# A change to a kernel

A Trainium2 kernel in raw Bass. Each change is traced through the code before it is run; then its result is given, and at the end why.

## The inputs

From the reference program:

~~~python
D_MODEL = 1024
BATCH = 1
SEQ = 256
DEPTH = 2
HGRN_HEADS = 4
HGRN_HEAD_DIM = 128
HGRN_WIDTH = HGRN_HEADS * HGRN_HEAD_DIM
HGRN_CHUNK = 64
SB_HEADS = 8
SB_HEAD_DIM = 64
SB_WIDTH = SB_HEADS * SB_HEAD_DIM
SB_BLOCK = 128
FFN_DIM = 3584
N_EXPERTS = 8
TOP_K = 2
RMS_EPS = 1e-6
IN_WIDTH = 4 * HGRN_WIDTH + 3 * SB_WIDTH + 2 * D_MODEL
GRID_W = 64
CTX_LEN = 256
HEAD_DIM = 64
MIX_WIDTH = D_MODEL
GROUP_WIDTH = MIX_WIDTH // 2
N_Q_HEADS = GROUP_WIDTH // HEAD_DIM
N_KV_HEADS = N_Q_HEADS // 4
KV_WIDTH = N_KV_HEADS * HEAD_DIM
HYENA_WIDTH = GROUP_WIDTH
HYENA_ORDER = 2
HYENA_SHORT_CONV = 3
HYENA_EMB = 33
HYENA_HIDDEN = 64
HYENA_DECAY_TARGET = 1e-2
HYENA_SHORT_DECAY_PCT = 0.3
HYENA_LONG_DECAY_PCT = 1.5
Q_BLOCK = 128
WINDOW = 128
NA_ROWS = 8
NA_COLS = 16
ROPE_THETA = 10000.0
EPS = 1e-6
NEG_INF = -1e30
N_EVEN = (DEPTH + 1) // 2
N_ODD = DEPTH // 2
EVEN_SPLITS = (GROUP_WIDTH, KV_WIDTH, KV_WIDTH, (HYENA_ORDER + 1) * HYENA_WIDTH, GROUP_WIDTH, HYENA_WIDTH)
def setup_inputs(seed=0):
    out = dict(first_inputs(seed))
    for name, value in second_inputs(seed + 1).items():
        if name != "x":
            out[name + "_2"] = value
    return out
def setup_inputs(seed=0):
    import zlib
    import numpy as np
    out = dict(_drawn_inputs(seed))
    spreads = {}
    factors = {'hgrn_lb_logits': 2.962,
     'hgrn_out_norm': 2.982,
     'glob_q_norm_2': 8.0,
     'glob_k_norm_2': 8.0,
     'hy_conv_b_2': 2.693,
     'win_q_norm_2': 8.0,
     'win_k_norm_2': 8.0,
     'win_sink_2': 8.0,
     'nat_q_norm_2': 8.0,
     'nat_k_norm_2': 8.0,
     'nat_rpb_2': 38.292}
    for name, (base, spread) in spreads.items():
        noise = np.random.default_rng([zlib.crc32(name.encode()), seed]).standard_normal(out[name].shape)
        drawn = base * np.exp(spread * noise) if base else spread * noise
        out[name] = jnp.asarray(drawn.astype(out[name].dtype))
    for name, factor in factors.items():
        out[name] = (out[name] * factor).astype(out[name].dtype)
    return out
~~~

## The kernel

This version passes the check below. Parts that the changes do not touch are left out, as marked.

~~~python
from contextlib import ExitStack
import numpy as np
import concourse.bass as bass
from concourse import mybir
F32 = mybir.dt.float32
F32R = mybir.dt.float32r
BF16 = mybir.dt.bfloat16
I32 = mybir.dt.int32
ACT = mybir.ActivationFunctionType
ALU = mybir.AluOpType
AX = mybir.AxisListType
P = 128
D = 1024
KD = D // P
S = 256
F = 3584
E = 8
PW = 2048
RING = 6
# ... lines 20 to 24 left out
IN2 = 13
ADA = 12
OUTP = 4
# ... lines 28 to 32 left out
PANELS = BLOCK1 + 2 * LAYER2
# ... lines 34 to 36 left out
C_Q, C_K, C_V, C_HU, C_G, C_HG = 0, 4, 5, 6, 18, 22
# ... lines 38 to 93 left out
def two_blocks(nc, panels, x_in, ctx_in, consts_in, small_in, dft_in, decay_in, pos_in, w1_in, w2_in, w3_in,
               skip_in, rpb_in, out):
    stack = ExitStack()
    with stack:
# ... lines 98 to 100 left out
        def sem(name):
            if name not in sems:
                sems[name] = stack.enter_context(nc.semaphore(name))
            return sems[name]
        seen = {}
        def nth(eng, name, k=1):
            key = (eng.engine, name)
            seen[key] = seen.get(key, 0) + k
            return seen[key]
        ring = sb("ring", RING * PW)
        at_ring = nc.sbuf_base - 4 * RING * PW
# ... lines 112 to 114 left out
        at_hT = nc.sbuf_base
        hT = sb("hT", KD * 512)
        at_proj = nc.sbuf_base
# ... lines 118 to 120 left out
        at_arena = nc.sbuf_base
        arena = sb("arena", 9728)
# ... lines 123 to 133 left out
        def over(name, at, first, words):
            return nc.alloc_sbuf_tensor_at(name, [P, words], F32R, offset=at + 4 * first)[:, :]
        W_high = over("W_high", at_proj, 0, SPLIT * PW)
        W_low = over("W_low", at_proj, SPLIT * PW, SPLIT * PW)
        h_high = over("h_high", at_yT, 0, KD * S)
        h_low = over("h_low", at_yT, KD * S, KD * S)
        xe_parts = over("xe_parts", at_hT, 0, 4 * KD * P)
        M_high = over("M_high", at_proj, 0, RING * PW)
        hid_high = over("hid_high", at_arena, 2048, 1024)
        hid_low = over("hid_low", at_arena, 3072, 1024)
        P_high = over("P_high", at_arena, 0, 4 * PW)
        ring_low = over("ring_low", at_ring, 0, RING * PW)
        h_parts = over("h_parts", at_hT, 0, KD * 512).rearrange("p (k n) -> p k n", k=KD)
        y_parts = over("y_parts", at_yT, 0, KD * 512).rearrange("p (k n) -> p k n", k=KD)
        B_high = (over("B_high_0", at_cT, 0, PW), over("B_high_1", at_proj, 22 * 512, PW),
                  over("B_high_2", at_yT, 2048, PW))
        N_high = (over("N_high_even", at_arena, 6144, PW), over("N_high_odd", at_proj, 22 * 512, PW))
        def wide_high(p, a, b):
            at = (1, 3, 0)[p % 3] * PW
            return P_high[:, at + a:at + b]
# ... lines 154 to 165 left out
        def moe_high(p, a, b):
            s = p % RING
            return M_high[:, s * PW + a:s * PW + b]
# ... lines 169 to 171 left out
        def wide_low(p, a, b):
            s = p % RING
            return ring_low[:, s * PW + a:s * PW + b]
        h3 = hT[:, :].rearrange("p (k n) -> p k n", k=KD)
        y3 = yT[:, :].rearrange("p (k n) -> p k n", k=KD)
        x3 = xT[:, :].rearrange("p (k n) -> p k n", k=KD)
        c3 = cT[:, :].rearrange("p (k n) -> p k n", k=KD)
        ones1 = cst[:, K_ONE:K_ONE + 1]
        eps1 = cst[:, K_EPS:K_EPS + 1]
        ADA_BANK = (1, 6)
        def ada(layer, a, b):
            return ada_both[:, 48 * layer + a:48 * layer + b]
        ADA_ROWS = (8704, 4096)
# ... lines 185 to 190 stand in the diff
            return ps[:, b:b + n, :].rearrange("p b n -> p (b n)")
        def slot(p, a, b):
            s = p % RING
            return ring[:, s * PW + a:s * PW + b]
        def qk_chunks(layer):
            if layer == 0:
                return [(C_Q + c, 512, 0, True) for c in range(4)] + [(C_K, 512, 1, True)]
# ... lines 198 to 258 left out
        LANDED = [sem(f"panel_landed_{s}") for s in range(RING)]
        DONE = sem("panels_multiplied")
        def split(t, p, a, b):
            s = p % SPLIT
            return t[:, s * PW + a:s * PW + b]
        @block.sync
        def _(sp):
            def load(p, s):
                sp.dma_start(ring[:, s * PW:(s + 1) * PW], panels[bass.ds(p, 1), :, :].rearrange("a p n -> p (a n)")) \
                  .then_inc(LANDED[s], 16)
            sp.dma_start(xT[:, :], x_in).then_inc(sem("inputs_landed"), 16)
            sp.dma_start(sml[:, :], small_in).then_inc(sem("inputs_landed"), 16)
# ... lines 271 to 284 stand in the diff
            def mm(o, w, m, start, stop, skip=False):
                return nc.tensor.matmul(o, w, m, start=start, stop=stop, skip_group_check=skip)
            def landed(p, rounds=0):
                pe.wait_ge(LANDED[p % RING], 16 * (p // RING + 1) + rounds * 16)
            def take():
                p = at[0]
                at[0] += 1
                landed(p)
                return p
            def panel_T(p, b, n, rhs):
                for m in range(2):
                    o = bank(b)[:, m * 256:m * 256 + n] if n <= 256 else bank(b + m)
                    for k in range(KD):
                        last = mm(o, slot(p, k * 256 + m * P, k * 256 + (m + 1) * P), rhs(k), k == 0, k == KD - 1)
# ... lines 299 to 321 left out
            def mm3(o, w, m, start, stop, skip=False):
                mm(o, w[0], m[0], start, False, skip)
                mm(o, w[0], m[1], False, False, skip)
                return mm(o, w[1], m[0], False, stop, skip)
            def W1(q, a, b):
                return wide_high(q, a, b), wide_low(q, a, b)
            def parts(t, k, a=0, b=S):
                return t[:, k, S + a:S + b], t[:, k, a:b]
            def take_split():
                p = at[0]
                at[0] += 1
                pe.wait_ge(sem("wide_panel_split"), nth(pe, "wide_panel_split"))
                return p
            def project1(layer):
# ... lines 336 to 338 left out
                for i in range(IN1):
# ... lines 340 to 342 left out
                    high = proj_high(i)
                    W = lambda a, b: (high[:, a:b], wide_low(q, a, b))
                    for k, m in ([(k, m) for k in range(KD) for m in range(2)] if i == 0 else
# ... lines 346 to 352 left out
                        if i == 0:
                            last = mm3(bank(5)[:, m * S:(m + 1) * S], w, x, False, k == KD - 1, True)
                        else:
                            last = mm3(bank(5 + i % 3)[:, m * S:(m + 1) * S], w, x, k == 0, k == KD - 1)
                    last.then_inc(DONE, 1)
# ... lines 358 to 467 left out
            def mix_out(layer):
                pe.wait_ge(sem("y_parts_ready"), nth(pe, "y_parts_ready", 3))
                for j in range(2):
                    if j:
                        pe.wait_ge(sem("proj_copied"), IN1 * (layer + 1))
                    for br in range(2):
# ... lines 474 to 479 left out
                        last.then_inc(DONE, 1)
# ... lines 481 to 493 left out
                w_out(0, q0, 4, KD).then_inc(DONE, 1)
                w_out(1, q1, 4, KD).then_inc(DONE, 1)
                mean_square(0, MEAN_BANK[1])
                for j in range(2, OUTP):
                    w_out(j, take_split(), 0, KD).then_inc(DONE, 1)
                    mean_square(j - 1, MEAN_BANK[1])
                mean_square(3, MEAN_BANK[1])
            def every_expert(p0):
                hb = [arena[:, 1024:1536], arena[:, 1536:2048]]
                def up(p, f, r):
                    landed(p, r)
                    landed(p + 1, r)
                    for j in range(2):
                        for m in range(2):
                            for k in range(KD):
# ... lines 509 to 511 left out
                                if j == 1 and m == 1 and k % 4 == 3:
                                    last.then_inc(DONE, 1)
                def down(p, f, r, count):
# ... lines 515 to 521 left out
                    last.then_inc(DONE, 1)
# ... lines 523 to 543 left out
            def dense_layer(p0):
                def up(p, b, count):
# ... lines 546 to 551 left out
                    last.then_inc(DONE, 1)
                def down(p, f, count, hidden):
# ... lines 554 to 561 left out
                    last.then_inc(DONE, 1)
# ... lines 563 to 570 left out
                last.then_inc(DONE, 1)
# ... lines 572 to 622 left out
            def compact_experts(p0):
# ... lines 624 to 643 left out
                def up(ex, s, first, i):
# ... lines 645 to 651 left out
                    last.then_inc(DONE, 1)
# ... lines 653 to 658 left out
                def down(s, i):
# ... lines 660 to 669 left out
                    last.then_inc(DONE, 1)
# ... lines 671 to 722 left out
            def conditioning(layer, first, last_p):
                for p in range(first, last_p):
# ... lines 725 to 729 left out
                    last.then_inc(DONE, 1)
# ... lines 731 to 781 left out
            def project2(layer):
# ... lines 783 to 802 left out
                for p in range(IN2):
                    q = at[0]
                    at[0] += 1
                    pe.wait_ge(sem("wide_panel_split"), nth(pe, "wide_panel_split"))
                    W2 = lambda a, b: (N_high[p % 2][:, a:b], wide_low(q, a, b))
# ... lines 808 to 812 left out
                    if layer == 1 and p == 0:
                        for k in range(KD):
                            pe.wait_ge(sem("h_mod_split"), nth(pe, "h_mod_split"))
                            for m in range(2):
                                last = mm3(bank(b + m)[:, 0:n], W2(k * 256 + m * P, k * 256 + (m + 1) * P),
                                           X(k, 0, n), k == 0, k == KD - 1)
                        last.then_inc(DONE, 1)
# ... lines 820 to 822 left out
                    if layer == 1 and p in (7, 8):
                        for tb in range(4):
                            for k in range(KD):
                                last = mm3(bank(b, 2)[:, tb * S:(tb + 1) * S], X(k, tb * P, (tb + 1) * P),
                                           W2(k * 256, (k + 1) * 256), k == 0, k == KD - 1)
                    elif p == 2:
                        for k in range(KD):
                            mm3(bank(b), W2(k * 256, k * 256 + P), X(k, 0, 512), k == 0, k == KD - 1)
                        for tb in range(4):
                            for k in range(KD):
                                last = mm3(bank(b + 1)[:, tb * P:(tb + 1) * P], X(k, tb * P, (tb + 1) * P),
                                           W2(k * 256 + P, (k + 1) * 256), k == 0, k == KD - 1)
                    else:
                        for m in range(2):
                            for k in range(KD):
                                last = mm3(bank(b + m)[:, 0:n], W2(k * 256 + m * P, k * 256 + (m + 1) * P),
                                           X(k, 0, n), k == 0, k == KD - 1)
                    last.then_inc(DONE, 1)
# ... lines 841 to 849 left out
            def hyena():
                nat = yT[:, :]
                for j in range(8):
# ... lines 853 to 857 left out
                    for c in range(4):
                        last = nc.tensor.transpose(bank(j % 2)[:, c * P:(c + 1) * P],
                                                   proj[:, (C_HU + part * 4 + c) * 512 + tb * P:][:, 0:P], K(K_ID))
# ... lines 861 to 897 left out
            def attend(layer):
# ... lines 899 to 901 left out
                for i in range(n + 3):
                    if i < n:
# ... lines 904 to 911 left out
                        last.then_inc(sem("scores_ready"), 1)
# ... lines 913 to 919 left out
                    if i >= 3:
# ... lines 921 to 923 left out
                        if j >= 2:
                            pe.wait_ge(sem("o_gated"), nth(pe, "o_gated"))
                        o = bank(4 + j % 2)[u["half"] * 64:u["half"] * 64 + 64, 0:P]
                        nch = u["keys"] // P
                        for c in range(nch):
                            last = mm(o, u["v"](c), probsT(j)[:, c * P:(c + 1) * P], c == 0, c == nch - 1)
                        last.then_inc(sem("o_ready"), 1)
                pe.wait_ge(sem("o_gated"), nth(pe, "o_gated", 2))
                nth(pe, "probs_scaled_exp", 2)
            def out2(layer):
# ... lines 934 to 948 stand in the diff
                if layer == 0:
                    mean_square_both(3)
            pv_count = [0]
            qk_done = [0]
            pe.wait_ge(sem("cond_ready"), nth(pe, "cond_ready"))
            conditioning(0, 0, 2)
            for j in range(4):
                mean_square(j, MEAN_BANK[0])
            hyena_filters()
            for layer in range(2):
# ... lines 959 to 962 left out
                out2(layer)
        @block.scalar
        def _(act):
# ... lines 966 to 970 left out
            def f(o, i, fn, **kw):
                return nc.scalar.activation(o, i, fn, **kw)
            panel = [0]
            def multiplied(k):
                panel[0] += k
                act.wait_ge(DONE, panel[0])
# ... lines 977 to 983 left out
            def square_both(j):
                act.wait_ge(sem("both_part"), nth(act, "both_part"))
                c = slice(2 * j, 2 * j + 2)
                f(h3[:, c, 0:S], x3[:, c, :], ACT.Square)
                f(h3[:, c, S:512], c3[:, c, :], ACT.Square).then_inc(sem("pair_squared"), 1)
# ... lines 989 to 996 left out
            def wide_part(p):
                act.wait_ge(LANDED[p % RING], 16 * (p // RING + 1))
                if p > 2:
                    act.wait_ge(DONE, p - 2)
                f(wide_high(p, 0, PW), ring[:, (p % RING) * PW:(p % RING + 1) * PW], ACT.Copy) \
                    .then_inc(sem("wide_panel_high"), 1)
            def half_parts(j):
                f(h_parts[:, 4 * j:4 * j + 4, S:512], h3[:, 4 * j:4 * j + 4, 0:S], ACT.Copy) \
                    .then_inc(sem("h_parts_high"), 1)
            def proj_part(p0, i):
# ... lines 1007 to 1010 left out
                act.wait_ge(LANDED[q % RING], 16 * (q // RING + 1))
                if i > 2:
                    act.wait_ge(DONE, q - 2)
                f(proj_high(i), ring[:, (q % RING) * PW:(q % RING + 1) * PW], ACT.Copy) \
                    .then_inc(sem("wide_panel_high"), 1)
            def project1(layer):
                prelude, level, hgrn_square, hgrn_root = hgrn(layer)
                y_high, stick_log, stick_exp = stick()
                p0 = panel[0]
                for k in range(KD):
                    act.wait_ge(sem("h_ready"), nth(act, "h_ready"))
                    f(h_parts[:, k, S:512], h3[:, k, 0:S], ACT.Copy).then_inc(sem("h_parts_high"), 1)
                proj_part(p0, 1)
                proj_part(p0, 2)
                for i in range(IN1):
                    multiplied(1)
                    p = PANEL_AT[i]
                    f(proj[:, p * 512:(p + 1) * 512], bank(5 + i % 3), ACT.Copy,
# ... lines 1029 to 1048 left out
                    elif t == 8:
                        act.wait_ge(sem("level_scores_ready"), nth(act, "level_scores_ready", 9))
                        f(arena[:, 8192:8704], bank(4), ACT.Copy).then_inc(sem("cross_copied"), 1)
# ... lines 1052 to 1057 left out
                    elif t == 11:
                        act.wait_ge(sem("hgrn_done"), nth(act, "hgrn_done"))
                        f(y_parts[:, 0:4, S:512], y3[:, 0:4, 0:S], ACT.Copy).then_inc(sem("y_parts_high"), 1)
# ... lines 1061 to 1064 left out
                    elif t == 15:
                        y_high(0)
# ... lines 1067 to 1069 left out
                    elif t == 18:
                        y_high(1)
# ... lines 1072 to 1115 left out
            def stick():
                def y_high(g):
                    act.wait_ge(sem("stick_o_ready"), nth(act, "stick_o_ready"))
                    f(y_parts[:, 4 + 2 * g:6 + 2 * g, S:512], bank(4).rearrange("p (c n) -> p c n", c=2),
                      ACT.Copy).then_inc(sem("y_parts_high"), 1)
# ... lines 1121 to 1131 left out
            def every_expert(p0):
                sg = [arena[:, 0:512], arena[:, 512:1024]]
                def silu(p, f_, more):
                    act.wait_ge(DONE, more + (p + 1))
# ... lines 1136 to 1141 left out
            def high_part(p, before, rounds):
                act.wait_ge(LANDED[p % RING], rounds * 16 + 16 * (p // RING + 1))
                act.wait_ge(DONE, before + (p - 2))
                f(split(W_high, p, 0, PW), ring[:, (p % RING) * PW:(p % RING + 1) * PW], ACT.Copy) \
                    .then_inc(sem("panel_high"), 1)
            def silu_and_high(p0, e, before, n, src, made):
                sg = [arena[:, 0:n], arena[:, 512:512 + n]]
                eF, eR = e * FFN, e * (FFN // RING)
                def silu(p, f_, more):
                    act.wait_ge(DONE, more + (p + 1))
                    f(sg[f_ % 2], bank(f_ % 2)[:, 0:n], ACT.Silu).then_inc(sem("gate_activated"), 1)
                def hidden(f_, count):
                    act.wait_ge(sem(made), count)
                    a = (f_ % 2) * 512
                    f(hid_high[:, a:a + n], src(f_), ACT.Copy).then_inc(sem("hidden_high"), 1)
# ... lines 1157 to 1169 left out
            def dense_layer(p0):
                for k in range(KD):
                    act.wait_ge(sem("h_ready"), nth(act, "h_ready"))
                    f(h_high[:, k * S:(k + 1) * S], h3[:, k, 0:S], ACT.Copy).then_inc(sem("h_high_ready"), 1)
# ... lines 1174 to 1176 left out
            def compact_experts(p0):
                sg = [arena[:, 0:256], arena[:, 512:768]]
                def high(p, i=0):
                    q = p0 + p
                    act.wait_ge(LANDED[q % RING], i * 16 + 16 * (q // RING + 1))
                    f(moe_high(q, 0, PW), ring[:, (q % RING) * PW:(q % RING + 1) * PW], ACT.Copy) \
                        .then_inc(sem("moe_panel_high"), 1)
                def hidden_high(s, i):
                    act.wait_ge(sem("moe_turned"), i * 2 + (s + 1))
                    a = (s % 2) * 512
                    f(hid_high[:, a:a + S], bank(2 + s % 2)[:, 0:S], ACT.Copy).then_inc(sem("moe_hidden_high"), 1)
                def tokens_high(ex):
                    act.wait_ge(sem("tokens_gathered"), ex + 1)
                    f(xe_high(ex), bank(6, 2), ACT.Copy).then_inc(sem("tokens_high"), 1)
                def rows(ex):
                    act.wait_ge(DONE, p0 + first_of(ex * FSTEP + FSTEP) + (3 if ex < E - 1 else 1))
                    f(yS, bank(4, 2), ACT.Copy).then_inc(sem("rows_copied"), 1)
                def step(ex, fs, i=0):
# ... lines 1195 to 1205 left out
                    act.wait_ge(DONE, i * 6 + (p0 + first_of(s) + 2))
# ... lines 1207 to 1223 left out
            for layer in range(2):
# ... lines 1225 to 1243 left out
                else:
# ... lines 1245 to 1252 left out
                    f(hN, bank(0, 4), ACT.Copy).then_inc(sem("h_tokens_copied"), 1)
                    act.wait_ge(sem("slot_weights_ready"), nth(act, "slot_weights_ready"))
                    f(G[:, S:], bank(4, 4), ACT.Copy).then_inc(sem("slot_weights_copied"), 1)
# ... lines 1256 to 1274 left out
            def conditioning_rows(layer):
                b = ADA_BANK[layer]
                for r in range(3):
                    o = arena[32 * r:32 * r + 2, ADA_ROWS[layer]:ADA_ROWS[layer] + 1024].rearrange("p (b n) -> p b n", b=2)
                    f(o, ps[32 * r:32 * r + 2, b:b + 2, :], ACT.Copy).then_inc(sem("ada_rows_copied"), 1)
            def modulated_high(layer):
                for k, s in ([(k, s) for k in range(KD) for s in range(2)] if layer == 0 else
                             [(k, s) for s in range(2) for k in range(KD)]):
                    act.wait_ge(sem("h_scaled"), nth(act, "h_scaled"))
                    f(y_parts[:, k, s * S:(s + 1) * S], h3[:, k, s * S:(s + 1) * S], ACT.Identity,
                      bias=ada(layer, 2 * k + s, 2 * k + s + 1)).then_inc(sem("h_mod_high"), 1)
            def hyena_filters():
                norm_squares()
                for _ in range(2):
                    act.wait_ge(sem("filter_phase_ready"), nth(act, "filter_phase_ready"))
                    src = proj[0:64, 2944:3200]
                    dst = proj[0:64, 2304:2560] if _ == 0 else proj[0:64, 2560:2816]
                    f(dst, src, ACT.Sin).then_inc(sem("filter_hidden_ready"), 1)
                for o in range(2):
# ... lines 1294 to 1297 left out
                    if o == 0:
                        norm_root(512)
                        act.wait_ge(DONE, panel[0])
                        conditioning_rows(0)
                        modulated_high(0)
                    else:
                        narrow_part(panel[0], 0)
                        act.wait_ge(sem("filter_spectrum_ready"), 2)
                        narrow_part(panel[0], 1)
            def narrow_part(p0, p):
                q = p0 + p
                act.wait_ge(LANDED[q % RING], 16 * (q // RING + 1))
                if p >= 2:
                    act.wait_ge(DONE, q - 1)
                f(N_high[p % 2], ring[:, (q % RING) * PW:(q % RING + 1) * PW], ACT.Copy) \
                    .then_inc(sem("wide_panel_high"), 1)
            def project2(layer):
# ... lines 1315 to 1326 left out
                for p in range(IN2):
                    multiplied(1)
                    if p + 2 < IN2:
                        narrow_part(p0, p + 2)
# ... lines 1331 to 1337 left out
                    f(o, i, ACT.Silu if p >= 9 else ACT.Copy).then_inc(sem("pair_copied"), 1)
# ... lines 1339 to 1341 left out
                    if any(squares[c] == p + 1 for c in range(len(chunks))):
                        act.wait_ge(sem("pair_copied"), IN2 * layer + p + 1)
# ... lines 1344 to 1347 left out
            def hyena():
                nat = yT[:, :]
                for j in range(8):
                    act.wait_ge(sem("natural_ready"), nth(act, "natural_ready"))
                    f(nat[:, j * 512:(j + 1) * 512], bank(j % 2), ACT.Copy).then_inc(sem("natural_copied"), 1)
            def attend(layer):
                us = attention_units(layer)
                n = len(us)
                def turned_copy(j):
# ... lines 1357 to 1360 left out
                    f(probsT(j)[:, 0:kk], bank(2 + j % 2)[:, 0:kk], ACT.Copy).then_inc(sem("probsT_ready"), 1)
                for i in range(n + 2):
                    if i < n:
# ... lines 1364 to 1367 left out
                        if u["kind"] != "plain":
                            act.wait_ge(sem("scores_ready"), nth(act, "scores_ready"))
                            if i >= 2:
                                act.wait_ge(sem("probs_scaled_exp"), exps[0] - 1)
                            f(scores_sb(i)[:, S:512], bank(6 + i % 2)[:, 0:S], ACT.Copy, scale=0.125) \
# ... lines 1373 to 1379 left out
                        else:
                            nth(act, "scores_ready")
                            act.wait_ge(sem("max_ready"), nth(act, "max_ready"))
                            f(pr[:, 0:u["keys"]], bank(i % 2)[:, 0:u["keys"]], ACT.Exp, bias=nm, scale=0.125,
                              accum_out=acc).then_inc(sem("probs_scaled_exp"), 1)
                            if i >= 2:
                                turned_copy(i - 2)
# ... lines 1387 to 1410 stand in the diff
                if layer == 0:
                    hyena()
                    panel[0] += ADA
# ... lines 1414 to 1419 stand in the diff
            act.wait_ge(sem("out_stored"), 16)
        @block.gpsimd
        def _(pool):
            pool.memset(zrow[:, :], 0.0).then_inc(sem("accumulators_free"), 1)
            for layer in range(2):
                k = arena[:, 1024:2048]
                for lv in range(8):
# ... lines 1427 to 1436 left out
            for o in range(2):
# ... lines 1438 to 1444 left out
                pool.tensor_tensor(hm, a[:, :, 0, :], a[:, :, 1, :], ALU.subtract).then_inc(sem("taps_combined"), 1)
        @block.vector
        def _(dve):
# ... lines 1448 to 1454 left out
            def multiplied(k):
                panel[0] += k
                dve.wait_ge(DONE, panel[0])
# ... lines 1458 to 1477 left out
            def project1_low(k):
                dve.wait_ge(sem("h_parts_high"), nth(dve, "h_parts_high"))
                V.tensor_tensor(h_parts[:, k, 0:S], h3[:, k, 0:S], h_parts[:, k, S:512].bitcast(F32),
                                ALU.subtract).then_inc(sem("h_parts_ready"), 1)
            def dense_low(k):
                dve.wait_ge(sem("h_high_ready"), nth(dve, "h_high_ready"))
                V.tensor_tensor(h_low[:, k * S:(k + 1) * S], h3[:, k, 0:S], h_high[:, k * S:(k + 1) * S].bitcast(F32),
                                ALU.subtract).then_inc(sem("h_split"), 1)
            def wide_part(p):
                dve.wait_ge(sem("wide_panel_high"), nth(dve, "wide_panel_high"))
                V.tensor_tensor(wide_low(p, 0, PW), ring[:, (p % RING) * PW:(p % RING + 1) * PW],
                                wide_high(p, 0, PW).bitcast(F32), ALU.subtract).then_inc(sem("wide_panel_split"), 1)
            def half_parts(j):
                dve.wait_ge(sem("h_parts_high"), nth(dve, "h_parts_high"))
                V.tensor_tensor(h_parts[:, 4 * j:4 * j + 4, 0:S], h3[:, 4 * j:4 * j + 4, 0:S],
                                h_parts[:, 4 * j:4 * j + 4, S:512].bitcast(F32), ALU.subtract) \
                    .then_inc(sem("h_parts_ready"), 1)
            def proj_part(p0, i):
# ... lines 1496 to 1500 left out
                V.tensor_tensor(wide_low(q, 0, PW), ring[:, (q % RING) * PW:(q % RING + 1) * PW],
                                proj_high(i).bitcast(F32), ALU.subtract).then_inc(sem("wide_panel_split"), 1)
# ... lines 1503 to 1628 left out
            def stick():
# ... lines 1630 to 1632 left out
                def y_low(part):
                    dve.wait_ge(sem("y_parts_high"), nth(dve, "y_parts_high"))
                    if part == 0:
                        V.tensor_tensor(y_parts[:, 0:4, 0:S], y3[:, 0:4, 0:S], y_parts[:, 0:4, S:512].bitcast(F32),
                                        ALU.subtract).then_inc(sem("y_parts_ready"), 1)
# ... lines 1638 to 1681 left out
            def low_part(p, count):
                dve.wait_ge(sem("panel_high"), count)
                V.tensor_tensor(split(W_low, p, 0, PW), ring[:, (p % RING) * PW:(p % RING + 1) * PW],
                                split(W_high, p, 0, PW).bitcast(F32), ALU.subtract).then_inc(sem("panel_split"), 1)
            def hidden_and_low(p0, more, first, before, n, src):
                sg = [arena[:, 0:n], arena[:, 512:512 + n]]
                hb = [arena[:, 1024:1024 + n], arena[:, 1536:1536 + n]]
                def hidden(p, f, more, count):
                    dve.wait_ge(DONE, more + (p + 2))
# ... lines 1691 to 1713 left out
            def dense_layer(p0):
# ... lines 1715 to 1717 left out
                dve.wait_ge(DONE, p0 + FFN)
# ... lines 1719 to 1790 left out
            def compact_experts(p0):
                sg = [arena[:, 0:256], arena[:, 512:768]]
                hb = [arena[:, 1024:1280], arena[:, 1536:1792]]
                def low(p, i=0):
                    q = p0 + p
                    dve.wait_ge(sem("moe_panel_high"), i * 6 + (p + 1))
                    V.tensor_tensor(wide_low(q, 0, PW), ring[:, (q % RING) * PW:(q % RING + 1) * PW],
                                    moe_high(q, 0, PW).bitcast(F32), ALU.subtract).then_inc(sem("moe_split"), 1)
                def hidden_low(s, i):
                    dve.wait_ge(sem("moe_hidden_high"), i * 2 + (s + 1))
                    a = (s % 2) * 512
                    V.tensor_tensor(hid_low[:, a:a + S], bank(2 + s % 2)[:, 0:S], hid_high[:, a:a + S].bitcast(F32),
                                    ALU.subtract).then_inc(sem("moe_hidden_split"), 1)
# ... lines 1804 to 1844 left out
            def every_expert(p0):
                sg = [arena[:, 0:512], arena[:, 512:1024]]
                hb = [arena[:, 1024:1536], arena[:, 1536:2048]]
                def gated(p, f, more, count):
                    dve.wait_ge(DONE, more + (p + 2))
# ... lines 1850 to 1868 left out
                with dve.Fori(0, E - 1) as e:
                    steps(e)
                    gated(p0 + 41, 0, e * FFN, e * FSTEP + (FSTEP + 1))
                    dve.wait_ge(DONE, e * FFN + (p0 + 44))
                    weigh(e)
                steps(E - 1)
                dve.wait_ge(DONE, p0 + E * FFN)
# ... lines 1876 to 1957 left out
            def modulated_low(layer, k, s):
                dve.wait_ge(sem("h_mod_high"), nth(dve, "h_mod_high"))
                a = slice(s * S, (s + 1) * S)
                V.scalar_tensor_tensor(h_parts[:, k, a], h3[:, k, a], ada(layer, 2 * k + s, 2 * k + s + 1),
                                       y_parts[:, k, a].bitcast(F32), ALU.add, ALU.subtract) \
                    .then_inc(sem("h_mod_split"), 1)
            def project2(layer):
                p0 = panel[0]
                if layer:
                    dve.wait_ge(sem("root_ready"), nth(dve, "root_ready"))
                    for s, src in enumerate((x3, c3)):
                        r = rstd[:, s * S:(s + 1) * S]
                        step(V.reciprocal(r, r))
                        for k in range(KD):
                            V.scalar_tensor_tensor(h3[:, k, s * S:(s + 1) * S], src[:, k, :],
# ... lines 1973 to 1979 left out
                for p in range(IN2):
                    if p + 2 < IN2:
                        narrow_part(p0, p + 2)
# ... lines 1983 to 1993 left out
                dve.wait_ge(sem("pair_copied"), IN2 * (layer + 1))
                if layer == 0:
                    announce("short_conv_done")
            def short_conv(j):
                hu = proj[:, (C_HU + j) * 512:(C_HU + j + 1) * 512]
                t = arena[:, 8192 + (j % 2) * 512:8704 + (j % 2) * 512]
                src, dst = (a.rearrange("p (s t) -> p s t", s=2) for a in (hu, t))
                w = lambda n: sml[:, S_CW + 3 * j + n:S_CW + 3 * j + n + 1]
                step(V.tensor_scalar(dst, src, w(1), sml[:, S_CB + j:S_CB + j + 1], ALU.mult, ALU.add))
                step(V.scalar_tensor_tensor(dst[:, :, 1:S], src[:, :, 0:S - 1], w(0), dst[:, :, 1:S],
                                            ALU.mult, ALU.add))
                step(V.scalar_tensor_tensor(dst[:, :, 0:S - 1], src[:, :, 1:S], w(2), dst[:, :, 0:S - 1],
                                            ALU.mult, ALU.add))
                step(V.tensor_copy(hu, t))
            def narrow_part(p0, p):
                q = p0 + p
                dve.wait_ge(sem("wide_panel_high"), nth(dve, "wide_panel_high"))
                V.tensor_tensor(wide_low(q, 0, PW), ring[:, (q % RING) * PW:(q % RING + 1) * PW],
                                N_high[p % 2].bitcast(F32), ALU.subtract).then_inc(sem("wide_panel_split"), 1)
# ... lines 2013 to 2028 left out
            def hyena():
                dve.wait_ge(sem("natural_copied"), nth(dve, "natural_copied", 8))
                nat = yT[:, :]
                for o in range(2):
                    for s in range(2):
                        dve.wait_ge(sem("z_spectrum_ready"), nth(dve, "z_spectrum_ready"))
                        Y = hT[:, s * 2048:(s + 1) * 2048]
                        for m in range(2):
# ... lines 2037 to 2042 left out
                            step(V.tensor_tensor(re, re, t0, ALU.subtract))
# ... lines 2044 to 2052 left out
                        else:
                            p2 = proj[:, (C_HU + 8) * 512:(C_HU + 12) * 512].rearrange("p (c n) -> p c n", c=4)
# ... lines 2055 to 2057 left out
                            signal(V.tensor_tensor(y3[:, 4:8, a], bank(4, 2).rearrange("p (c n) -> p c n", c=4),
                                                   p2[:, :, a], ALU.mult), "hyena_y_done")
            def attend(layer):
                us = attention_units(layer)
                n = len(us)
                if layer == 1:
                    dve.wait_ge(sem("position_bias_landed"), 16 * 32)
# ... lines 2065 to 2067 left out
                for i in range(n + 4):
                    if i < n:
                        u = us[i]
                        dve.wait_ge(sem("scores_ready"), nth(dve, "scores_ready"))
# ... lines 2072 to 2090 left out
                        dve.wait_ge(sem("probs_scaled_exp"), nth(dve, "probs_scaled_exp"))
                        pr = probs(j)[:, 0:us[j]["keys"]]
                        rs = stat[:, 12 + j % 4:13 + j % 4]
                        step(V.reciprocal(rs, stat[:, 8 + j % 4:9 + j % 4]))
                        signal(V.tensor_scalar(pr, pr, rs, None, ALU.mult), "probs_ready")
                    if i >= 4:
                        u = us[i - 4]
# ... lines 2098 to 2111 stand in the diff
                            step(V.scalar_tensor_tensor(
                                dst[:, c, :], bank(c)[:, s * S:(s + 1) * S],
# ... lines 2114 to 2119 stand in the diff
            for layer in range(2):
                project2(layer)
                panel[0] += IN2
                if layer == 0:
                    hyena()
                    panel[0] += ADA
                attend(layer)
                out2(layer)
def _columns(w):
    n = w.shape[1] // 256
    return w.reshape(KD, P, n, 256).transpose(2, 1, 0, 3).reshape(n, P, PW)
def _branch(w):
    return w.reshape(4, P, 2, 512).transpose(2, 1, 0, 3).reshape(2, P, PW)
def _rows(w):
    return w.reshape(FSTEP, 2, P, D).transpose(0, 2, 1, 3).reshape(FSTEP, P, PW)
def _chunks(v):
    return v.reshape(-1, P).T
def kernel(**inputs):
# ... lines 2138 to 2140 left out
    panels = np.empty((PANELS, P, PW), np.float32)
    at = 0
    def put(block):
        nonlocal at
        panels[at:at + len(block)] = block
        at += len(block)
# ... lines 2147 to 2155 left out
    def put_experts():
        last = None
        for e in range(E):
# ... lines 2159 to 2161 left out
            for f in range(FSTEP):
                for half in range(2):
                    put(pair[f, 4 * half:4 * half + 4].transpose(1, 0, 2).reshape(1, P, PW))
# ... lines 2165 to 2168 left out
    for layer in range(2):
# ... lines 2170 to 2184 left out
    for layer in range(2):
# ... lines 2186 to 2194 left out
    assert at == PANELS
# ... lines 2196 to 2227 left out
~~~

## The check

Each version is built for the chip and then run in the instruction-level simulator with its race detector on. The run must end, and the outputs must be finite and agree with the reference within bounds. A version can fail by a data race, a semaphore race, a deadlock, NaN or inf, wrong values, a read of memory that it has not written, or a refusal by the build. The simulator fills memory that was never written with NaN and refuses most reads of bytes that still belong to an earlier tile. The race detector takes semaphore waits and drains, with what follows from them, as order. Queue order serves between TensorE's matmuls and transposes, except in the row-tile case below; on another engine it does not order a compute instruction's write after an earlier compute instruction's read, whatever the distance. It also counts as data races, when nothing orders them, two engines on one PSUM bank and 32-partition quadrant, reads included; two matmuls from different row tiles of one tiling mode into one bank and quadrant; and two Pool instructions in which different Q7 cores both read or both write the same 16 partitions, the cores being counted from each operand's start partition. A wait on an engine's compute instruction covers its earlier compute instructions. Most reads of SBUF or PSUM bytes last written under another tensor's name are refused, padding included.

## Change 1, to the kernel above

~~~diff
--- before.py
+++ after.py
@@ -185,6 +185,14 @@
         def ada_rows(layer, i):
             at = ADA_ROWS[layer] + (i // 3) * 512
             return arena[32 * (i % 3):32 * (i % 3) + 2, at:at + 512]
+        Y_FIRST = ((4, 5, 6, 7, 0, 1, 2, 3), (0, 1, 2, 3, 4, 5, 6, 7))
+        Y_high = (over("Y_high_0", at_proj, C_HU * 512, KD * 512), over("Y_high_1", at_hT, 0, KD * S))
+        O_high = ((over("O_high_0", at_proj, (C_HU + 8) * 512, PW), over("O_high_1", at_arena, 4096, PW)),
+                  (over("O_high_2", at_hT, 2048, PW), over("O_high_3", at_arena, 0, PW)))
+        Y_EARLY = 20
+        def y_high(layer, k):
+            n = 512 if layer == 0 else S
+            return Y_high[layer][:, k * n:(k + 1) * n]
         def K(at, n=P):
             return cst[:, at:at + n]
         def bank(b, n=1):
@@ -271,14 +279,24 @@
             sp.dma_start(cst[:, :], consts_in).then_inc(sem("inputs_landed"), 16)
             for s in range(RING):
                 load(s, s)
-            full = PANELS // RING
-            with sp.Fori(1, full) as r:
+            last_mixer = PANELS - IN2 - OUTP
+            looped = last_mixer // RING
+            with sp.Fori(1, looped) as r:
                 for s in range(RING):
                     sp.wait_ge(DONE, r * RING + (s - RING + 1))
                     load(r * RING + s, s)
-            for p in range(full * RING, PANELS):
+            biases = [(h, r) for h in range(8) for r in range(4)]
+            for p in range(looped * RING, PANELS):
                 sp.wait_ge(DONE, p - RING + 1)
                 load(p, p % RING)
+                if p - RING + 1 >= last_mixer:
+                    for h, r in biases[:4]:
+                        src = bass.AP(rpb_in.tensor, h * 465 + (7 - r) * 31 + 15 - 63, [[1, 64], [31, 4], [1, 64]])
+                        dst = arena[(r % 2) * 64:(r % 2) * 64 + 64, (h * 2 + r // 2) * S:(h * 2 + r // 2 + 1) * S]
+                        sp.dma_start(dst.rearrange("p (a b) -> p a b", a=4), src) \
+                          .then_inc(sem("position_bias_landed"), 16)
+                    biases = biases[4:]
+            assert not biases
         @block.tensor
         def _(pe):
             at = [0]
@@ -934,15 +952,22 @@
                 n = 512 if layer == 0 else S
                 if layer == 0:
                     conditioning_turn(1)
-                pe.wait_ge(sem("y2_ready"), nth(pe, "y2_ready"))
+                def chunk(k):
+                    return y_high(layer, k), y_parts[:, k, 0:n]
                 for j in range(OUTP):
                     if layer == 0 and j == 3:
                         pe.wait_ge(sem("ada_taken"), 2)
-                    q = take()
-                    for m in range(2):
-                        for k in range(KD):
-                            last = mm(bank(2 * j + m)[:, 0:n], slot(q, k * 256 + m * P, k * 256 + (m + 1) * P),
-                                      y3[:, k, 0:n], k == 0, k == KD - 1)
+                    pe.wait_ge(sem("out_panel_split"), nth(pe, "out_panel_split"))
+                    q = at[0]
+                    at[0] += 1
+                    high = O_high[layer][j % 2]
+                    for k, m in ([(k, m) for k in Y_FIRST[layer] for m in range(2)] if j == 0 else
+                                 [(k, m) for m in range(2) for k in Y_FIRST[layer]]):
+                        if j == 0 and m == 0:
+                            pe.wait_ge(sem("out_chunk_split"), nth(pe, "out_chunk_split"))
+                        a, b = k * 256 + m * P, k * 256 + (m + 1) * P
+                        last = mm3(bank(2 * j + m)[:, 0:n], (high[:, a:b], wide_low(q, a, b)), chunk(k),
+                                   k == Y_FIRST[layer][0], k == Y_FIRST[layer][-1])
                     last.then_inc(DONE, 1)
                     if layer == 0 and j:
                         mean_square_both(j - 1)
@@ -1387,24 +1412,48 @@
                         exps[0] += 1
                     else:
                         turned_copy(i - 2)
+                    if i == Y_EARLY:
+                        if layer:
+                            act.wait_ge(sem("o_gated"), n + 8)
+                        out_chunk_high(layer, Y_FIRST[layer][0])
+                        out_panel_high(layer, 0)
+                    if i == n - 2 and layer:
+                        act.wait_ge(sem("scores_ready"), 2 * n - 6)
+                        out_panel_high(layer, 1)
                 act.wait_ge(sem("o_ready"), nth(act, "o_ready", 2))
+            def out_chunk_high(layer, k):
+                m = 512 if layer == 0 else S
+                f(y_high(layer, k), y3[:, k, 0:m], ACT.Copy).then_inc(sem("out_chunk_high"), 1)
+            def out_panel_high(layer, j):
+                q = panel[0] + j
+                act.wait_ge(LANDED[q % RING], 16 * (q // RING + 1))
+                if j >= 2:
+                    act.wait_ge(DONE, q - 1)
+                f(O_high[layer][j % 2], ring[:, (q % RING) * PW:(q % RING + 1) * PW], ACT.Copy) \
+                    .then_inc(sem("out_panel_high"), 1)
+            def out2(layer):
+                act.wait_ge(sem("y2_ready"), nth(act, "y2_ready"))
+                for k in Y_FIRST[layer][1:]:
+                    out_chunk_high(layer, k)
+                if layer:
+                    out_panel_high(layer, 2)
+                    out_panel_high(layer, 3)
+                    return
+                act.wait_ge(sem("ada_taken"), 2)
+                out_panel_high(layer, 1)
+                narrow_part(panel[0] + OUTP, 0)
+                narrow_part(panel[0] + OUTP, 1)
+                out_panel_high(layer, 2)
+                square_both(0)
+                out_panel_high(layer, 3)
+                for j in range(1, 4):
+                    square_both(j)
             exps = [0]
             qk_done = [0]
             panel[0] += ADA
             hyena_filters()
             for layer in range(2):
                 if layer == 1:
-                    narrow_part(panel[0], 0)
-                    narrow_part(panel[0], 1)
-                    act.wait_ge(sem("y2_ready"), nth(act, "y2_ready"))
-                    for h in range(8):
-                        for r in range(4):
-                            src = bass.AP(rpb_in.tensor, h * 465 + (7 - r) * 31 + 15 - 63, [[1, 64], [31, 4], [1, 64]])
-                            dst = arena[(r % 2) * 64:(r % 2) * 64 + 64, (h * 2 + r // 2) * S:(h * 2 + r // 2 + 1) * S]
-                            act.dma_start(dst.rearrange("p (a b) -> p a b", a=4), src) \
-                               .then_inc(sem("position_bias_landed"), 16)
-                    for j in range(4):
-                        square_both(j)
                     norm_root(512)
                     modulated_high(1)
                 project2(layer)
@@ -1414,6 +1463,7 @@
                     act.wait_ge(DONE, panel[0])
                     conditioning_rows(1)
                 attend(layer)
+                out2(layer)
                 panel[0] += OUTP
             act.wait_ge(sem("x_done"), nth(act, "x_done", 1))
             act.dma_start(out, xT[:, :]).then_inc(sem("out_stored"), 16)
@@ -2098,14 +2148,38 @@
                         dve.wait_ge(sem("o_ready"), nth(dve, "o_ready"))
                         o = bank(4 + (i - 4) % 2)[u["half"] * 64:u["half"] * 64 + 64, 0:P]
                         signal(V.tensor_tensor(u["y"], o, u["gate"], ALU.mult), "o_gated")
+                    if i == Y_EARLY:
+                        out_chunk_low(layer, Y_FIRST[layer][0])
+                        out_panel_low(layer, 0)
+                    if i == n - 2 and layer:
+                        out_panel_low(layer, 1)
                 announce("y2_ready")
+            def out_chunk_low(layer, k):
+                m = 512 if layer == 0 else S
+                dve.wait_ge(sem("out_chunk_high"), nth(dve, "out_chunk_high"))
+                V.tensor_tensor(y_parts[:, k, 0:m], y3[:, k, 0:m], y_high(layer, k).bitcast(F32), ALU.subtract) \
+                    .then_inc(sem("out_chunk_split"), 1)
+            def out_panel_low(layer, j):
+                q = panel[0] + j
+                dve.wait_ge(sem("out_panel_high"), nth(dve, "out_panel_high"))
+                V.tensor_tensor(wide_low(q, 0, PW), ring[:, (q % RING) * PW:(q % RING + 1) * PW],
+                                O_high[layer][j % 2].bitcast(F32), ALU.subtract).then_inc(sem("out_panel_split"), 1)
             def out2(layer):
+                p0 = panel[0]
                 if layer == 0:
                     condition(1)
-                    narrow_part(panel[0] + OUTP, 0)
-                    narrow_part(panel[0] + OUTP, 1)
+                for k in Y_FIRST[layer][1:]:
+                    out_chunk_low(layer, k)
+                if layer == 0:
+                    out_panel_low(layer, 1)
+                    narrow_part(p0 + OUTP, 0)
+                    narrow_part(p0 + OUTP, 1)
                 for j in range(OUTP):
-                    multiplied(1)
+                    if j == 1 or (layer == 1 and j == 0):
+                        out_panel_low(layer, 2)
+                    if j == 2 or (layer == 1 and j == 1):
+                        out_panel_low(layer, 3)
+                    dve.wait_ge(DONE, p0 + j + 1)
                     for m in range(2):
                         for s, dst in enumerate((x3, c3)[:2 - layer]):
                             c = 2 * j + m
@@ -2114,6 +2188,7 @@
                                 ada(layer, 32 + 2 * c + s, 33 + 2 * c + s), dst[:, c, :], ALU.mult, ALU.add))
                     if layer == 0:
                         announce("both_part")
+                panel[0] = p0 + OUTP
                 if layer:
                     announce("x_done")
             hyena_filters()
~~~

### Trace

1. Hunks in order.
 - `Y_high`, `O_high` name new views over proj, hT and arena; `Y_FIRST` is an order of chunks and `Y_EARLY` a value of `i`.
 - sync: the loop ends at `looped`; the tail is longer and carries the 32 bias DMAs into arena 0..4095.
 - PE `out2`: drops `y2_ready` and `take`; uses `mm3` on split chunks and panels, waiting `out_panel_split` and `out_chunk_split`.
 - ACT `attend`: at `i == Y_EARLY` and `i == n - 2` makes high parts. New ACT `out2`. The bias DMAs, `narrow_part` and `square_both` leave the layer loop; `out2(layer)` is called before `panel[0] += OUTP`.
 - DVE `attend`/`out2`: low parts, written into `y_parts` and `wide_low`; `multiplied(1)` becomes `dve.wait_ge(DONE, p0 + j + 1)`.

2. Sync tail. With L = `last_mixer` = PANELS − 17, p runs from `looped * RING` ≤ L to L+16. `p - RING + 1 >= last_mixer` holds for p = L+5 .. L+16, which is 12 trips. Four biases go per trip, so 8 trips empty the list and `assert not biases` holds. The eighth trip waits DONE ≥ L+7, seven panels into `project2(1)` and before `attend(1)`. DVE waits `position_bias_landed` at 512 = 32·16, the full total. No cycle here.

3. Do the bias writes meet older arena users? The first needs DONE ≥ L, so the last panel matmul of `out2(0)`. That matmul waited `out_panel_split`, DVE's increment, which waited ACT's `out_panel_high`; each covers its engine's earlier work, the layer 0 attention included. Arena 0..4095 does not touch `O_high_1` (4096..6143) or `N_high_even` (6144..8191). Closed by `sp.wait_ge(DONE, p - RING + 1)`.

4. `O_high_1` begins at word 4096, as does `ADA_ROWS[1]`. ACT's `act.wait_ge(sem("ada_taken"), 2)` precedes `out_panel_high(layer, 1)`, and DVE runs `condition(1)` before its chunk lows in `out2`, so the rows are consumed first.

5. Layer 0 early chunk: is y3 chunk 4 ordered for ACT? `hyena_y_done` is DVE work before `attend(0)`, and ACT waits `max_ready`, a later DVE signal, for each plain unit. `Y_high_0` covers proj chunks 6..13 and `O_high_0` 14..17, both the old hyena inputs. The units' exact order and buffers (`attention_units`, `probs`, `scores_sb`) are left out, so whether 8 gated units of layer 1 finish chunk 0 cannot be read off.

6. PE without `y2_ready`: banks 0 and 1 could still be read by attention? PE's own attend ends with `pe.wait_ge(sem("o_gated"), nth(pe, "o_gated", 2))`, the last gating, behind every DVE read and the exps it needed. Each `mm3` group has its own bank, `start` comes on the first k and `stop` on the last. All `mm3` operands are F32R views.

7. Layer 0 of `out2`, order of waits. ACT: chunks, panel 1 high, two narrow parts, panel 2 (DONE ≥ p0+1), `square_both(0)`, panel 3 (DONE ≥ p0+2), the rest. DVE: chunks, panel 1 low, two narrow parts; j=0 waits DONE p0+1; j=1 calls `out_panel_low(0, 2)`; j=2 calls `out_panel_low(0, 3)`. With panel 0 in attend, DVE consumes `out_panel_high` 1, 2, 3, 4 and ACT produces 4. `mean_square_both(0)` after PE's j=1 needs `square_both(0)`, which needs only DONE p0+1. The layer goes through.

8. Layer 1 of DVE `out2`, run by hand. The conditions are
 `if j == 1 or (layer == 1 and j == 0): out_panel_low(layer, 2)` and
 `if j == 2 or (layer == 1 and j == 1): out_panel_low(layer, 3)`.
 The `j == 1` and `j == 2` terms are not limited to layer 0. So:
 - attend(1): panel 0, panel 1: `nth` gives 5 and 6.
 - j=0: panel 2, `nth` 7.
 - j=1: panel 2 again, `nth` 8; then panel 3, `nth` 9.
 - j=2: panel 3 again, `nth` 10.
 ACT makes 4 + 4 = 8 increments: layer 1 has panels 0, 1 in attend and 2, 3 in `out2`, then `return`. The wait for 9 can never be met. Does something earlier stop the run?

9. The second `out_panel_low(1, 2)` comes before that wait. Its wait for 8 is met after ACT's `out_panel_high(1, 3)`, itself after DONE ≥ p0+2. PE reaches that: j=0 has all chunks and panel 0, j=1 has split 6. Then the instruction reads `ring[:, (q % RING) * PW: ...]` with q = p0+2. The first call wrote those same bytes as `wide_low(q, 0, PW)`, that is under `ring_low`. Does sync reload the slot in between? The next panel in it would be p0+8, but p0+3 = PANELS−1 is the last panel, so no load follows. The bytes are last written under another tensor's name, and the check refuses such a read. In addition `O_high[1][0]` still holds panel 2.

10. The same instruction also writes `wide_low(p0+2)` while PE's j=2 matmuls, released by split 7, read it; nothing orders the two. That is a data race behind the read within one instruction. Its increment makes `out_panel_split` 8, which releases PE's j=3 on a `wide_low(p0+3)` nobody wrote: `ring` bytes from the DMA read under `ring_low`, another refused read. After these the DVE wait for 9 would hang.

11. Weighing. The repeated panel 2 in layer 1 is certain on every schedule. Its consequences in order are: the DVE read of `ring` bytes last written as `ring_low`, then the unordered write against PE, then the unreachable wait for 9. The read comes first, so the forecast is a refused read of bytes that belong to another tensor's name; the hang on `out_panel_high` is the next likeliest, then the race.

Verdict before the run: it reads memory that it has not written, or goes out of bounds (chance of passing: 3 in 100).

### Result

The version failed with a data race.

~~~text
RaceCondition: Single-core race (core 0)
WRITE(ring_low_58) without proper synchronization with prior op READ(ring_low_58) which is PE instruction #12505, but this WRITE is only synchronized with PE instructions through #12502.
Prior Instruction I-10608 :  PE Matmult out=[dt.float32@ps_set+2048:[[4096, 128], [1, 256]]] in=[dt.float32r@Y_high_1_67_set:[[2048, 128], [1, 256]], dt.float32r@ring_low_58_set+4096:[[12288, 128], [1, 128]]] start_tensor_calc=False stop_tensor_calc=False tile_size=(128, 128) tile_position=(0, 0) 
Current Instruction I-16287 : DVE TensorTensor wait:S[out_panel_high]>=8 out=[dt.float32r@ring_low_58_set+4096:[[12288, 128], [1, 2048]]] in=[dt.float32@ring_set+4096:[[12288, 128], [1, 2048]], dt.float32@O_high_2_70_set:[[2048, 128], [1, 2048]]] op=AluOpType.subtract  update:S[out_panel_split]++1
~~~

## Trying a fix

Step 10 found it. The `Matmult` #12505 into bank 4 is `j=2` of layer 1; the DVE instruction waiting `out_panel_high>=8` is step 8's repeated `out_panel_low(1, 2)`, on slot 2 of `ring_low_58`. Each low part must run once, two panels ahead in layer 0, three in layer 1.

~~~diff
--- before.py
+++ after.py
@@ -2176,7 +2176,7 @@
                     narrow_part(p0 + OUTP, 1)
                 for j in range(OUTP):
-                    if j == 1 or (layer == 1 and j == 0):
+                    if j == 1 - layer:
                         out_panel_low(layer, 2)
-                    if j == 2 or (layer == 1 and j == 1):
+                    if j == 2 - layer:
                         out_panel_low(layer, 3)
                     dve.wait_ge(DONE, p0 + j + 1)
~~~

Layer 0 still makes panels 2 and 3 at `j` 1 and 2; layer 1 makes them once each, at `j` 0 and 1. DVE then waits for `out_panel_high` up to 8, which is what ACT signals, and makes the 8 `out_panel_split` increments that PE takes. Panel 3 of layer 1 waits only for DONE p0+2, so no cycle appears. The remaining risk is a fault in the last panels or the closing store that the race hid, which seems small. Chance of passing: 90 in 100.

The patched version passed the check.

The run confirms that one split per panel in layer 1 passes the check; the patched version was not run on a chip. The patch cures the fault, gives up no overlap and adds no wait. Two wordings are off. "two panels ahead in layer 0, three in layer 1" should be one and two: panel 2 is split at `j=1` and `j=0`. "waits only for DONE p0+2" leaves out `LANDED` in `out_panel_high`.

## Why change 1 failed

The deciding rule is the checker's: semaphore waits and drains, with what follows from them, give order, and nothing ordered PE's read before the second DVE write. Before the change `take()` and `slot` fed PE straight from `ring`, and DVE wrote no output panel there.

A chip is harmed as well. The Trainium skill ("Trainium Architecture — The Big Picture") says that the engines run in parallel and synchronise only through semaphores. Here the rewrite subtracts the high part from bytes already reduced, and the wait for 9 exceeds ACT's total of 8.

The trace in hindsight. Steps 8 to 10 reach the cause and the reported pair; step 11 chooses the wrong kind of failure. Step 9 applies the check's rule on names rightly. Step 11 goes on to assert that "The read comes first", although step 10 puts the unordered write in that very instruction. Which of two checks speaks first within one instruction was assumed; the check's text gives no such order, and the run reported the race.

Step 11 also ranks the hang above the race. Step 10 had already placed the wait for 9 after that instruction, so by program order the race is met before the hang. A race needing only the missing order, between `out_panel_split` releasing j=2 and a DVE write bounded by DONE ≥ p0+2, was the safer forecast.

The counts in steps 2 and 8 hold on recount. The refused read, the early release of j=3 and the unmet wait all hang on the repeated calls, and the patched version has none of them. Whether the refused read would also have been raised was not tested.

To carry over. When a condition is widened for one layer with `or`, run it for every layer and count calls against the producer's increments. If the first run of an in-place split has released its consumer, a second run races with that read unless something orders the two, and even when ordered it subtracts the high part again.
